# A change to a kernel

A Trainium2 kernel in raw Bass. Each change is traced through the code before it is run; then its result is given, and at the end why.

## The inputs

From the reference program:

~~~python
D_MODEL = 1024
BATCH = 1
SEQ = 256
DEPTH = 2
N_A_LAYERS = DEPTH // 2
N_B_LAYERS = DEPTH - N_A_LAYERS
S5_GROUP = 16
S5_GROUPS = D_MODEL // S5_GROUP
S5_STATE = 64
N_HEADS = 16
HEAD_DIM = D_MODEL // N_HEADS
MOBA_BLOCK = 256
MOBA_TOPK = 3
Q_CHUNK = 32
D_FF = 256 * ((8 * D_MODEL // 3 + 255) // 256)
EPS = 1e-6
NEG = -1e30
kernel_name = 'hybrid_s5_moba_macaron_yoco'
_drawn_inputs = setup_inputs
def setup_inputs(seed: int = 0) -> dict:
    key = jax.random.key(seed)
    ks = jax.random.split(key, 22)
    f32 = jnp.float32
    n_a, n_b = N_A_LAYERS, N_B_LAYERS
    G, P, GC = S5_GROUPS, S5_STATE, S5_GROUP
    def nrm(k, shape, scale):
        return jax.random.normal(k, shape, f32) * scale
    def gain(k, shape):
        return 1.0 + 0.02 * jax.random.normal(k, shape, f32)
    n_idx = jnp.arange(P, dtype=f32)
    return {
        'x': jax.random.normal(ks[0], (BATCH, SEQ, D_MODEL), f32),
        'ffn1_norm': gain(ks[1], (DEPTH, D_MODEL)),
        'ffn1_w_in': nrm(ks[2], (DEPTH, D_MODEL, 2 * D_FF), D_MODEL ** -0.5),
        'ffn1_w_out': nrm(ks[3], (DEPTH, D_FF, D_MODEL), D_FF ** -0.5),
        'mix_norm': gain(ks[4], (DEPTH, D_MODEL)),
        'ffn2_norm': gain(ks[5], (DEPTH, D_MODEL)),
        'ffn2_w_in': nrm(ks[6], (DEPTH, D_MODEL, 2 * D_FF), D_MODEL ** -0.5),
        'ffn2_w_out': nrm(ks[7], (DEPTH, D_FF, D_MODEL), D_FF ** -0.5),
        's5_a_re': -0.5 + 0.01 * jax.random.normal(ks[8], (n_a, G, P), f32),
        's5_a_im': math.pi * n_idx + 0.01 * jax.random.normal(ks[9], (n_a, G, P), f32),
        's5_b_re': nrm(ks[10], (n_a, G, P, GC), (2 * GC) ** -0.5),
        's5_b_im': nrm(ks[11], (n_a, G, P, GC), (2 * GC) ** -0.5),
        's5_c_re': nrm(ks[12], (n_a, G, GC, P), P ** -0.5),
        's5_c_im': nrm(ks[13], (n_a, G, GC, P), P ** -0.5),
        's5_d': nrm(ks[14], (n_a, D_MODEL), 1.0),
        's5_log_step': jax.random.uniform(ks[15], (n_a, G), f32, math.log(1e-3), math.log(1e-1)),
        's5_w_glu': nrm(ks[16], (n_a, D_MODEL, 2 * D_MODEL), D_MODEL ** -0.5),
        'kv_norm': gain(ks[17], (D_MODEL,)),
        'w_kv': nrm(ks[18], (D_MODEL, 2 * D_MODEL), D_MODEL ** -0.5),
        'w_q': nrm(ks[19], (n_b, D_MODEL, D_MODEL), D_MODEL ** -0.5),
        'w_o': nrm(ks[20], (n_b, D_MODEL, D_MODEL), D_MODEL ** -0.5),
        'final_norm': gain(ks[21], (D_MODEL,)),
    }
def setup_inputs(seed=0):
    import zlib
    import numpy as np
    out = dict(_drawn_inputs(seed))
    spreads = {}
    factors = {'ffn1_norm': 4.609,
     'mix_norm': 5.778,
     'ffn2_norm': 5.108,
     's5_a_re': 8.0,
     's5_b_re': 2.77,
     's5_b_im': 2.745,
     's5_c_re': 2.786,
     's5_c_im': 2.774,
     'kv_norm': 7.363,
     'final_norm': 2.751}
    for name, (base, spread) in spreads.items():
        noise = np.random.default_rng([zlib.crc32(name.encode()), seed]).standard_normal(out[name].shape)
        drawn = base * np.exp(spread * noise) if base else spread * noise
        out[name] = __import__('jax').numpy.asarray(drawn.astype(out[name].dtype))
    for name, factor in factors.items():
        out[name] = (out[name] * factor).astype(out[name].dtype)
    return out
~~~

## The kernel

This version passes the check below. Parts that the changes do not touch are left out, as marked.

~~~python
import math
from contextlib import ExitStack
import concourse.bass as bass
from concourse import mybir
ALU = mybir.AluOpType
ACT = mybir.ActivationFunctionType
F32 = mybir.dt.float32
F32R = mybir.dt.float32r
AX_X = mybir.AxisListType.X
P = 128
TOK = 256
TT = TOK // P
D = 1024
DT = D // P
FF = 2816
FT = FF // P
HEADS = 16
HD = D // HEADS
PAIRS = HEADS // 2
SW = P + TOK
EPS = 1e-6
S5_G, S5_J, S5_N = 64, 16, 64
GP = S5_G // 2
PPT = GP // DT
STEP = 4
CH = TOK // STEP
NB = 512
HB = NB // 2
KU = 2
UW = KU * NB
RAW = 6
WS = 4
LEAD = 3
SMALLS = 27
BD_STEPS = 11
NEG = -1e30
ROUND = 1.5 * 2.0 ** 23
TWO_PI = (6.28125, 0.0019350051879882812, 2.0 * math.pi - 6.28125 - 0.0019350051879882812)
PI_LOW = 3.1415925
PHASES = [
# ... lines 41 to 45 left out
WEIGHTS = ("in0", "out0", "glu", "in1", "out1", "k", "v", "in2", "out2", "q", "o", "in3", "out3")
X_OF = {2: [(2, 1)], 4: [(3, 0), (4, 1)], 8: [(5, 0)], 10: [(6, 0)]}
FINAL = 12
class Phase:
    def __init__(self, n, name, blocks, kt, xbuf):
        self.n, self.name, self.blocks, self.kt, self.xbuf = n, name, blocks, kt, xbuf
        self.upb = kt // KU
        self.units = blocks * self.upb
def plan():
    out, unit, block, drained, acts, hid, sq, xt, xs, kq = [], 0, 0, 0, 0, 0, 0, 0, 0, 0
# ... lines 56 to 58 left out
        p.drained0, p.kq0 = drained, kq
# ... lines 60 to 69 left out
def trunk(nc, io, out):
    phases = plan()
# ... lines 72 to 74 left out
    def sb(name, shape, dt=F32, where=None):
        return (where or ctx).enter_context(nc.sbuf_tensor(name, shape, dt))
    def sem(name):
        return ctx.enter_context(nc.semaphore(name))
    with ctx:
# ... lines 80 to 85 left out
        prod = sb("prod", [P, 2, TT, HB])
        act_out = sb("act_out", [P, TT, HB])
        ident = sb("ident", [P, P])
        gains = sb("gains", [P, 7, DT])
# ... lines 90 to 111 left out
            pr = sb("pr", [P, 2, 2, SW], F32, area)
            pt = sb("pt", [P, 2, 2, SW], F32, area)
        hid_hi = sb("hid_hi", [P, FT, TOK], F32R)
        hid_lo = sb("hid_lo", [P, FT, TOK], F32R)
# ... lines 116 to 133 left out
        q_sb = sb("q_sb", [P, DT, TOK])
        kq = sb("kq", [P, TT, NB])
        o_tok = sb("o_tok", [P, 2, TT, P])
        mn = sb("mn", [P, HEADS, TT])
        rsum = sb("rsum", [P, 2, 2 * TT])
        last_gain = sb("last_gain", [P, D])
        x_hi, x_lo = (x0_hi, x1_hi), (x0_lo, x1_lo)
        fin = sb("fin", [P, TT, D])
        ps = ctx.enter_context(nc.psum_tensor("ps", [P, 8, 512], F32))
        KT, TA, TB = 4, 6, 7
        HN_BANK = (4, 5, 6, 7)
        def bank(gb, tok):
            return 2 * ((gb + 1) % 2) + tok
        landed = [sem(f"landed{i}") for i in range(RAW)]
        hi_done = sem("hi_done")
        lo_done = sem("lo_done")
        unit_used = sem("unit_used")
        tok0_done = sem("tok0_done")
        drained = sem("drained")
        kq_drained = sem("kq_drained")
        act_ready = sem("act_ready")
        hid_turned = sem("hid_turned")
        hid_hi_done = sem("hid_hi_done")
        hid_ready = sem("hid_ready")
        x_in = [sem(f"x_in{c}") for c in range(DT // 2)]
        h_in = [sem(f"h_in{q}") for q in range(TT)]
# ... lines 160 to 165 left out
        h_turned = sem("h_turned")
        x_hi_done = sem("x_hi_done")
        x_ready = sem("x_ready")
        gain_in = sem("gain_in")
        s5_exp = sem("s5_exp")
# ... lines 171 to 188 left out
        kq_ready = sem("kq_ready")
# ... lines 190 to 206 left out
        bank_read = {}
# ... lines 208 to 222 left out
        turned = {nc_: i for i, nc_ in enumerate((n, c) for n in (2, 4, 8, 10) for c in range(DT // 2))}
        NORM = {0: 1, 5: 4, 6: 4, 7: 4, 3: 3, 9: 5, 11: 6}
# ... lines 225 to 227 left out
        def _(sp):
            def load(gu):
                p, v = units[gu]
                if gu >= RAW:
                    sp.wait_ge(lo_done, gu - RAW + 1)
                b, j = divmod(v, p.upb)
                sp.dma_start(raw[:, gu % RAW, :], io[WEIGHTS[p.n]][b, :, j * UW:j * UW + UW])\
                  .then_inc(landed[gu % RAW], 16)
            for c in range(DT // 2):
                sp.dma_start(xt[:, 2 * c:2 * c + 2, :], io["xt"][:, 2 * c:2 * c + 2, :])\
                  .then_inc(x_in[c], 16)
                load(c)
            for q in range(TT):
                sp.dma_start(h[:, q, :], io["x"][q, :, :]).then_inc(h_in[q], 16)
            for gu in range(DT // 2, len(units)):
                load(gu)
            for n in range(2):
                for q in range(TT):
                    cols = slice(NB * n, NB * n + NB)
                    sp.wait_ge(out_ready, TT * n + q + 1)
                    sp.dma_start(out[q, :, cols], fin[:, q, cols]).then_inc(out_sent, 16)
            sp.wait_ge(out_sent, 16 * 2 * TT)
        @block.gpsimd
        def _(pool):
            pool.memset(ident[:, :], 0.0).then_inc(pool_step, 1)
            pool.memset(mhalf[:, :], -0.5).then_inc(consts, 1)
            pool.wait_ge(pool_step, 1)
# ... lines 255 to 271 left out
            steps = [7]
            def link(ins):
                ins.then_inc(pool_step, 1)
                steps[0] += 1
                pool.wait_ge(pool_step, steps[0])
            def tt(o, a, b, op):
                link(pool.tensor_tensor(o, a, b, op))
            def ts(o, a, s1, s2, op0=ALU.mult, op1=ALU.add):
                link(pool.tensor_scalar(o, a, s1, s2, op0, op1))
            def inverse_rms(n):
                count, parts = sq_at[n]
                pool.wait_ge(sq_done, count)
                tt(ms[:, :], ss[:, :, 0], ss[:, :, 1], ALU.add)
                for c in range(2, parts):
                    tt(ms[:, :], ms[:, :], ss[:, :, c], ALU.add)
                ts(ms[:, :], ms[:, :], 1.0 / D, EPS)
                pool.tensor_tensor(rs[:, :], ms[:, :], mhalf[:, :], ALU.pow).then_inc(rs_ready, 1)
            (A_RE, A_IM, LS, DTM, XA, TH, KK, RR, COS, MAG, SIN, HALF, LR, LI, NR, DEN, FR, FI,
             T1, T2, PR, PI, QR, QI, MAG4, UR, UI) = range(27)
            def s(i):
                return sm[:, i, :]
            def cmul(o_r, o_i, a_r, a_i, b_r, b_i, t1, t2):
                tt(t1, a_r, b_r, ALU.mult)
                tt(t2, a_i, b_i, ALU.mult)
                tt(o_r, t1, t2, ALU.subtract)
                tt(t1, a_r, b_i, ALU.mult)
                tt(t2, a_i, b_r, ALU.mult)
                tt(o_i, t1, t2, ALU.add)
# ... lines 300 to 338 left out
            def wide(i):
                return s(i).unsqueeze(2).broadcast_to([P, GP, S5_J])
            def t(i):
                return tmp[:, i, :].rearrange("p (g j) -> p g j", j=S5_J)
# ... lines 343 to 358 left out
                def b(i):
                    return s(i).unsqueeze(2).broadcast_to([P, GP, w])
                def part(k):
                    a = tmp[:, 2 * k:2 * k + 2, :].rearrange("p a x -> p (a x)")[:, 0:GP * w]
                    return a.rearrange("p (g c) -> p g c", c=w)
# ... lines 364 to 369 left out
            made["s5"] = steps[0]
            pool.wait_ge(unit_used, phases[1].unit0 + phases[1].units)
            for d in range(DT):
                b = d % 2
# ... lines 374 to 406 left out
            inverse_rms(8)
            pool.wait_ge(unit_used, phases[8].unit0 + phases[8].units)
            for q0, c0, w in ((0, 0, P), (P, P, TOK)):
                pool.iota(dist[:, c0:c0 + w], [[1, w]], base=-q0, channel_multiplier=-1,
                          allow_small_or_imprecise_dtypes=True).then_inc(dist_ready, 1)
            pool.wait_ge(dist_ready, 2)
            for q0, c0, w in ((0, 0, P), (P, P, TOK)):
# ... lines 414 to 423 left out
        def _(act):
            act.dma_start(gains[:, :, :], io["gains"]).then_inc(par_in, 16)
            act.dma_start(skip[:, :], io["skip"]).then_inc(par_in, 16)
            act.dma_start(sm[:, 0, :], io["a_re"]).then_inc(s5_a_in, 16)
# ... lines 428 to 437 left out
            def split(gu):
                if gu >= len(units):
                    return
                act.wait_ge(landed[gu % RAW], 16 * (gu // RAW + 1))
                if gu >= WS:
                    act.wait_ge(unit_used, gu - WS + 1)
                act.activation(w_hi[:, gu % WS, :], raw[:, gu % RAW, :], ACT.Copy)\
                   .then_inc(hi_done, 1)
            def block_done(p, b, q):
                if q == 0:
                    act.wait_ge(tok0_done, p.block0 + b + 1)
                else:
                    act.wait_ge(unit_used, p.unit0 + (b + 1) * p.upb)
            def gate(p, b):
                for q in range(TT):
                    block_done(p, b, q)
                    if b == 0 and q == 0 and p.name == "in":
                        act.wait_ge(rs_ready, NORM[p.n])
                    if p.block0 + b > 0:
                        act.wait_ge(drained, p.drained0 + TT * (b - 1) + q + 1)
                    act.wait_ge(sq_done, tally["sq"])
                    if p.name == "in":
                        act.activation(act_out[:, q, :], ps[:, bank(p.block0 + b, q), 0:HB],
                                       ACT.Silu, scale=rs[:, q:q + 1]).then_inc(act_ready, 1)
                    else:
                        act.activation(act_out[:, q, :], ps[:, bank(p.block0 + b, q), HB:NB],
                                       ACT.Sigmoid).then_inc(act_ready, 1)
            def high_hidden(p, b):
                hb = p.hid0 + b
                act.wait_ge(hid_turned, hb + 1)
                act.activation(hid_hi[:, 2 * b:2 * b + 2, :].rearrange("p f x -> p (f x)"),
                               ps[:, KT + hb % 2, :], ACT.Copy).then_inc(hid_hi_done, 1)
            def squares(p, b, w):
                for q in range(TT):
                    act.wait_ge(drained, p.drained0 + TT * b + q + 1)
                    act.wait_ge(sq_done, tally["sq"])
                    tally["sq"] += 1
                    act.activation(act_out[:, q, :] if w == HB else
                                   act_out[:, :, :].rearrange("p q x -> p (q x)"),
                                   h[:, q, w * b:w * b + w], ACT.Square,
                                   accum_out=ss[:, q, b:b + 1]).then_inc(sq_done, 1)
            def high_x(n, c):
                act.wait_ge(h_turned, turned[n, c] + 1)
                for gain, buf in X_OF[n]:
                    for i in range(2):
                        d = 2 * c + i
                        act.activation(x_hi[buf][:, d, :],
                                       ps[:, TA + turned[n, c] % 2, i * TOK:i * TOK + TOK],
                                       ACT.Copy, scale=gains[:, gain, d:d + 1]).then_inc(x_hi_done, 1)
            def drain_kq(p, b):
                if b == 0:
                    act.wait_ge(rs_ready, NORM[p.n])
                for q in range(TT):
                    block_done(p, b, q)
                    if p.kq0 or b:
                        act.wait_ge(kq_turned, p.kq0 + TT * b)
                    act.activation(kq[:, q, :], ps[:, bank(p.block0 + b, q), :], ACT.Copy,
                                   scale=rs[:, q:q + 1]).then_inc(kq_drained, 1)
            def after(p, b, j):
                if p.name in ("in", "glu") and j == 0:
                    gate(p, b)
                if p.name == "in" and j == 2:
                    high_hidden(p, b)
                if p.name == "glu" and j == 1:
                    squares(p, b, HB)
                    high_x(p.n, b)
                if p.name in ("out", "o") and j == 0:
                    squares(p, b, NB)
                if p.n in (4, 8, 10) and j == 1:
                    for c in (2 * b, 2 * b + 1):
                        high_x(p.n, c)
                if p.name in ("k", "q") and j == 0:
                    drain_kq(p, b)
            def dense(n, chained=True):
                p = phases[n]
                for b in range(p.blocks):
                    for j in range(p.upb):
                        if b:
                            after(p, b - 1, j)
                        elif chained:
                            after(phases[n - 1], phases[n - 1].blocks - 1, j)
                        split(p.unit0 + b * p.upb + j + LEAD)
                        if n == 0 and b == 0 and j == 1:
                            s5_angles()
            def s5_angles():
                act.wait_ge(s5_small, 1)
                act.activation(sm[:, 9, :], sm[:, 4, :], ACT.Exp).then_inc(s5_exp, 1)
                act.activation(sm[:, 10, :], sm[:, 7, :], ACT.Sin).then_inc(s5_exp, 1)
                act.activation(sm[:, 11, :], sm[:, 7, :], ACT.Sin, scale=0.5).then_inc(s5_exp, 1)
            act.wait_ge(par_in, 32)
            for d in range(DT):
                if d % 2 == 0:
                    act.wait_ge(x_in[d // 2], 16)
                act.activation(x_hi[0][:, d, :], xt[:, d, :], ACT.Copy, scale=gains[:, 0, d:d + 1])\
                   .then_inc(x_hi_done, 1)
                if d == 1:
                    split(0)
# ... lines 535 to 551 left out
            def input_tile(d):
                act.wait_ge(hn_turned, d // 2 + 1)
                act.activation(u[:, d, :].rearrange("p (s c) -> p s c", c=CH),
                               ps[:, HN_BANK[d // 2], d % 2 * TOK:d % 2 * TOK + TOK]
                               .rearrange("p (c s) -> p s c", s=STEP),
                               ACT.Copy, scale=gains[:, 1, d:d + 1]).then_inc(u_ready, 1)
            def prep_copy(d):
                act.wait_ge(prep_done, d + 1)
                if d >= 2:
                    act.wait_ge(v_done, d - 1)
                for r, b in ((0, TA), (1, TB)):
                    act.activation(w2_t[:, d % 2, r, :, :].rearrange("p s x -> p (s x)"), ps[:, b, :],
                                   ACT.Copy).then_inc(prep_copied, 1)
            def k_copy(d):
                act.wait_ge(k_done, d + 1)
                if d >= 2:
                    act.wait_ge(y_done, d - 1)
                act.activation(k_t[:, d % 2, :, :].rearrange("p s x -> p (s x)"),
                               ps[:, TA, 0:P], ACT.Copy).then_inc(k_copied, 1)
            def gelu(d):
                act.wait_ge(y_done, d + 1)
                if d >= 2:
                    act.wait_ge(x_ready, DT + d - 1)
                act.activation(prod[:, 0, d % 2, :].rearrange("p (c s) -> p c s", s=STEP),
                               ps[:, 4 + d % 2, 0:TOK].rearrange("p (s c) -> p c s", c=CH),
                               ACT.Gelu_apprx_tanh).then_inc(z_ready, 1)
                act.wait_ge(z_ready, d + 1)
                act.activation(x_hi[0][:, d, :], prod[:, 0, d % 2, :], ACT.Copy).then_inc(x_hi_done, 1)
            prep_copy(0)
            for d in range(DT):
# ... lines 582 to 592 left out
            gelu(DT - 1)
            dense(2, False)
            dense(3)
            act.dma_start(last_gain[:, :], io["last_gain"].broadcast_to([P, D])).then_inc(gain_in, 16)
            for n in range(4, 10):
                dense(n)
            def exps(i):
                if i >= 2:
                    act.wait_ge(t_done, i - 1)
                for g in range(2):
                    for q, a, w in ((0, 0, P), (1, P, TOK)):
                        act.wait_ge(mn_ready, 4 * i + 2 * g + q + 1)
                        act.activation(pr[:, i % 2, g, a:a + w], sc[:, i % 2, g, a:a + w], ACT.Exp,
                                       scale=-1.0, bias=mn[:, 2 * i + g, q:q + 1]).then_inc(exp_done, 1)
            def pt_copy(i):
                act.wait_ge(t_done, i + 1)
                if i >= 2:
                    act.wait_ge(o_done, i - 1)
                for g in range(2):
                    act.activation(pt[:, i % 2, g, :], ps[:, 2 + g, 0:SW], ACT.Copy)\
                       .then_inc(pt_ready, 1)
            def high_o(i):
                act.wait_ge(o_turned, i + 1)
                act.activation(x_hi[1][:, i, :], ps[:, 5, 0:TOK], ACT.Copy).then_inc(x_hi_done, 1)
            exps(0)
            drain_kq(phases[9], 1)
            exps(1)
            for i in range(PAIRS + 2):
                if i < PAIRS:
                    pt_copy(i)
                if i + 2 < PAIRS:
                    exps(i + 2)
                if i >= 2:
                    high_o(i - 2)
            dense(10, False)
            dense(11)
            dense(12)
            squares(phases[12], 1, NB)
        @block.vector
        def _(dve):
            tally = {"x": 0, "step": 0}
            def link(ins):
                ins.then_inc(dve_step, 1)
                tally["step"] += 1
                dve.wait_ge(dve_step, tally["step"])
            def split(gu):
                if gu >= len(units):
                    return
                dve.wait_ge(hi_done, gu + 1)
                dve.tensor_tensor(w_lo[:, gu % WS, :], raw[:, gu % RAW, :],
                                  w_hi[:, gu % WS, :].bitcast(F32), ALU.subtract)\
                   .then_inc(lo_done, 1)
            def block_done(p, b, q):
                if q == 0:
                    dve.wait_ge(tok0_done, p.block0 + b + 1)
                else:
                    dve.wait_ge(unit_used, p.unit0 + (b + 1) * p.upb)
            def low_x(src, dst, d, gain=None):
                tally["x"] += 1
                dve.wait_ge(x_hi_done, tally["x"])
                if gain is None:
                    ins = dve.tensor_tensor(dst[1][:, d, :], src, dst[0][:, d, :].bitcast(F32),
                                            ALU.subtract)
                else:
                    ins = dve.scalar_tensor_tensor(dst[1][:, d, :], src, gains[:, gain, d:d + 1],
                                                   dst[0][:, d, :].bitcast(F32),
                                                   ALU.mult, ALU.subtract)
                ins.then_inc(x_ready, 1)
            def low_turned(n, c):
                dve.wait_ge(x_hi_done, tally["x"] + 2 * len(X_OF[n]))
                for gain, buf in X_OF[n]:
                    for i in range(2):
                        low_x(ps[:, TA + turned[n, c] % 2, i * TOK:i * TOK + TOK],
                              (x_hi[buf], x_lo[buf]), 2 * c + i, gain)
            def gated(p, b):
                for q in range(TT):
                    dve.wait_ge(act_ready, p.acts0 + TT * b + q + 1)
                    gb = p.block0 + b
                    if p.name == "in":
                        hb = p.hid0 + b
                        if hb >= 2:
                            dve.wait_ge(hid_turned, hb - 1)
                        dve.scalar_tensor_tensor(prod[:, hb % 2, q, :], ps[:, bank(gb, q), HB:NB],
                                                 rs[:, q:q + 1], act_out[:, q, :],
                                                 ALU.mult, ALU.mult).then_inc(drained, 1)
                    else:
                        cols = slice(HB * b, HB * b + HB)
                        link(dve.tensor_tensor(prod[:, 0, q, :], ps[:, bank(gb, q), 0:HB],
                                               act_out[:, q, :], ALU.mult))
                        dve.tensor_tensor(h[:, q, cols], h[:, q, cols], prod[:, 0, q, :], ALU.add)\
                           .then_inc(drained, 1)
            def low_hidden(p, b):
                hb = p.hid0 + b
                dve.wait_ge(hid_hi_done, hb + 1)
                dve.tensor_tensor(hid_lo[:, 2 * b:2 * b + 2, :].rearrange("p f x -> p (f x)"),
                                  ps[:, KT + hb % 2, :],
                                  hid_hi[:, 2 * b:2 * b + 2, :].rearrange("p f x -> p (f x)")
                                  .bitcast(F32), ALU.subtract).then_inc(hid_ready, 1)
            def residual(p, b):
                for q in range(TT):
                    block_done(p, b, q)
                    cols = slice(NB * b, NB * b + NB)
                    dve.scalar_tensor_tensor(h[:, q, cols], ps[:, bank(p.block0 + b, q), :],
                                             0.5 if p.name == "out" else 1.0, h[:, q, cols],
                                             ALU.mult, ALU.add).then_inc(drained, 1)
            def values(p, b):
                if b == 0:
                    dve.wait_ge(rs_ready, NORM[p.n])
                for q in range(TT):
                    block_done(p, b, q)
                    dve.tensor_scalar(v_sb[:, q, HEADS // 2 * b:HEADS // 2 * (b + 1), 0:HD],
                                      ps[:, bank(p.block0 + b, q), :]
                                      .rearrange("p (n x) -> p n x", x=HD),
                                      rs[:, q:q + 1], None, ALU.mult).then_inc(drained, 1)
            def turned_kq(p, b):
                for c in range(2):
                    t = p.kq0 + 2 * b + c
                    d = 4 * b + 2 * c
                    dve.wait_ge(kq_turned, t + 1)
                    dst = (k_sb if p.name == "k" else q_sb)[:, d:d + 2, :]
                    dve.tensor_scalar(dst.rearrange("p f x -> p (f x)"), ps[:, KT + c, :],
                                      1.0 if p.name == "k" else HD ** -0.5, None, ALU.mult)\
                       .then_inc(kq_ready, 1)
            def after(p, b, j):
                if p.name in ("in", "glu") and j == 0:
                    gated(p, b)
                if p.name == "in" and j == 2:
                    low_hidden(p, b)
                if p.name == "glu" and j == 1:
                    low_turned(p.n, b)
                if p.name in ("out", "o") and j == 0:
                    residual(p, b)
                if p.n in (4, 8, 10) and j == 1:
                    for c in (2 * b, 2 * b + 1):
                        low_turned(p.n, c)
                if p.name == "v" and j == 0:
                    values(p, b)
                if p.name in ("k", "q") and j == 1:
                    turned_kq(p, b)
            def score_banks(i):
                return (0, 1) if i % 2 else (6, 7)
            def bias_min(i):
                dve.wait_ge(s_done, i + 1)
# ... lines 736 to 738 left out
                for g in range(2):
                    n = 2 * i + g
                    for q, a, w in ((0, 0, P), (1, P, TOK)):
                        dve.tensor_tensor_reduce(out=sc[:, i % 2, g, a:a + w],
# ... lines 743 to 745 left out
                                                 accum_out=mn[:, n, q:q + 1]).then_inc(mn_ready, 1)
            def dense(n, chained=True):
                p = phases[n]
                for b in range(p.blocks):
                    for j in range(p.upb):
                        if b:
                            after(p, b - 1, j)
                        elif chained:
                            after(phases[n - 1], phases[n - 1].blocks - 1, j)
                        split(p.unit0 + b * p.upb + j + LEAD)
                        if n == 9 and b == 1 and j == 3:
                            bias_min(0)
# ... lines 758 to 771 left out
            for c in range(2):
                for q in range(TT):
                    dve.tensor_scalar(hn[:, q, NB * c:NB * c + NB], h[:, q, NB * c:NB * c + NB],
                                      rs[:, q:q + 1], None, ALU.mult).then_inc(hn_ready, 1)
            def table(t, d):
                return t[:, PPT * d:PPT * d + PPT, :].unsqueeze(2).broadcast_to([P, PPT, 2, CH])
            def wait_steps(n):
                tally["step"] += n
                dve.wait_ge(dve_step, tally["step"])
            def scan_tile(d):
# ... lines 782 to 792 left out
                dve.tensor_tensor(rot_in[:, :, 1, :], rot_a[:, :, 1, :], rot_b[:, :, 0, :],
                                  ALU.subtract).then_inc(dve_step, 1)
                wait_steps(2)
                dve.wait_ge(bd_ready, BD_STEPS * (d + 1))
# ... lines 797 to 808 left out
                dve.tensor_tensor(states[:, b, :, 0, :], rot_a[:, :, 0, :], rot_b[:, :, 1, :],
                                  ALU.subtract).then_inc(st_ready, 1)
                dve.tensor_tensor(states[:, b, :, 1, :], rot_a[:, :, 1, :], rot_b[:, :, 0, :],
                                  ALU.add).then_inc(st_ready, 1)
            def add_skip(d):
                dve.wait_ge(k_copied, d + 1)
                dve.scalar_tensor_tensor(k_t[:, d % 2, 0, :], eye[:, :], skip[:, d:d + 1],
                                         k_t[:, d % 2, 0, :], ALU.mult, ALU.add).then_inc(k_ready, 1)
            for d in range(DT + 2):
# ... lines 818 to 822 left out
                if d >= 2:
                    low_x(prod[:, 0, d % 2, :], (x_hi[0], x_lo[0]), d - 2)
            dense(2, False)
            for n in range(3, 10):
                dense(n)
            def normalise(i):
                dve.wait_ge(o_done, i + 1)
                if i >= 2:
                    dve.wait_ge(o_turned, i - 1)
                o = ps[:, 4, 0:2 * TT * (HD + 1)].rearrange("p (x c) -> p x c", c=HD + 1)
                link(dve.reciprocal(rsum[:, i % 2, :].unsqueeze(2), o[:, :, HD:HD + 1]))
                dve.tensor_tensor(o_tok[:, i % 2, :, :].rearrange("p q (g c) -> p (q g) c", g=2),
                                  o[:, :, 0:HD],
                                  rsum[:, i % 2, :].unsqueeze(2).broadcast_to([P, 2 * TT, HD]),
                                  ALU.mult).then_inc(o_ready, 1)
            bias_min(1)
            turned_kq(phases[9], 1)
            for i in range(PAIRS + 2):
                if i + 2 < PAIRS:
                    bias_min(i + 2)
                if 1 <= i <= PAIRS:
                    normalise(i - 1)
                if i >= 2:
                    low_x(ps[:, 5, 0:TOK], (x_hi[1], x_lo[1]), i - 2)
            dense(10, False)
            dense(11)
            dense(12)
            residual(phases[12], 1)
            dve.wait_ge(gain_in, 16)
            dve.wait_ge(rs_ready, 7)
            for n in range(2):
                for q in range(TT):
                    cols = slice(NB * n, NB * n + NB)
                    dve.scalar_tensor_tensor(fin[:, q, cols], h[:, q, cols], rs[:, q:q + 1],
                                             last_gain[:, cols], ALU.mult, ALU.mult)\
                       .then_inc(out_ready, 1)
        @block.tensor
        def _(pe):
            def mm(o, w, x, start, stop):
                return pe.matmul(o, w, x, start=start, stop=stop, skip_group_check=True)
            def turn_hidden(p, b):
                hb = p.hid0 + b
                pe.wait_ge(drained, p.drained0 + TT * (b + 1))
                if hb >= 2:
                    pe.wait_ge(hid_ready, hb - 1)
                if p.n == 7 and b < 2:
                    pe.wait_ge(kq_ready, 4)
                for f in range(2):
                    for q in range(TT):
                        last = pe.transpose(ps[:, KT + hb % 2, f * TOK + q * P:f * TOK + q * P + P],
                                            prod[:, hb % 2, q, f * P:f * P + P], ident[:, :])
                last.then_inc(hid_turned, 1)
            def turn_h(p, c):
                t = turned[p.n, c]
                if c >= 2 or p.n != 2:
                    before = (p.n, c - 2) if c >= 2 else ({4: 2, 8: 4, 10: 8}[p.n], c + 2)
                    pe.wait_ge(x_ready, bank_read[before])
                for i in range(2):
                    for q in range(TT):
                        d = 2 * c + i
                        last = pe.transpose(ps[:, TA + t % 2, i * TOK + q * P:i * TOK + q * P + P],
                                            h[:, q, d * P:d * P + P], ident[:, :])
                last.then_inc(h_turned, 1)
            def turn_kq(p, b):
                pe.wait_ge(kq_drained, p.kq0 + TT * (b + 1))
                for c in range(2):
                    t = p.kq0 + 2 * b + c
                    if t >= 2:
                        pe.wait_ge(kq_ready, t - 1)
                    for i in range(2):
                        for q in range(TT):
                            a = (2 * c + i) * P
                            last = pe.transpose(ps[:, KT + c, i * TOK + q * P:i * TOK + q * P + P],
                                                kq[:, q, a:a + P], ident[:, :])
                    last.then_inc(kq_turned, 1)
            def after(p, b, j):
                if p.name == "in" and j == 1:
                    turn_hidden(p, b)
                if p.name == "glu" and j == 0:
                    pe.wait_ge(drained, p.drained0 + TT * (b + 1))
                    turn_h(p, b)
                if p.n in (4, 8, 10) and j == 0:
                    pe.wait_ge(drained, p.drained0 + TT * (b + 1))
                    for c in (2 * b, 2 * b + 1):
                        turn_h(p, c)
                if p.name in ("k", "q") and j == 0:
                    turn_kq(p, b)
            def unit(p, b, j):
                gu = p.unit0 + b * p.upb + j
                gb = p.block0 + b
                hi, lo = (hid_hi, hid_lo) if p.name == "out" else (x_hi[p.xbuf], x_lo[p.xbuf])
                pe.wait_ge(lo_done, gu + 1)
                if p.name == "out" and b == 0:
                    pe.wait_ge(hid_ready, phases[p.n - 1].hid0 + j + 1)
                for q in range(TT):
                    if j == 0 and gb >= 2:
                        before, c = blocks[gb - 2]
                        if before.name in ("k", "q"):
                            pe.wait_ge(kq_drained, before.kq0 + TT * c + q + 1)
                        else:
                            pe.wait_ge(drained, before.drained0 + TT * c + q + 1)
                    o = ps[:, bank(gb, q), :]
                    for i in range(KU):
                        k = KU * j + i
                        if b == 0 and q == 0 and p.name not in ("out", "v"):
                            pe.wait_ge(x_ready, x_at[p.n, k])
                        x, xl = hi[:, k, q * P:q * P + P], lo[:, k, q * P:q * P + P]
                        a = slice(i * NB, i * NB + NB)
                        mm(o, x, w_hi[:, gu % WS, a], k == 0, False)
                        mm(o, x, w_lo[:, gu % WS, a], False, False)
                        last = mm(o, xl, w_hi[:, gu % WS, a], False, k == p.kt - 1)
                    if q == 0 and j == p.upb - 1:
                        last.then_inc(tok0_done, 1)
                last.then_inc(unit_used, 1)
            def dense(n, chained=True):
                p = phases[n]
                for b in range(p.blocks):
                    for j in range(p.upb):
                        unit(p, b, j)
                        if b:
                            after(p, b - 1, j)
                        elif chained:
                            after(phases[n - 1], phases[n - 1].blocks - 1, j)
                        if n == 9 and b == 1 and j >= 2:
                            scores(j - 2)
            def scores(i):
                pe.wait_ge(kq_ready, 4 + i // 2 + 1)
                if i == 1:
                    pe.wait_ge(kq_drained, phases[9].kq0 + TT)
                if i >= 2:
                    pe.wait_ge(mn_ready, 4 * (i - 1))
                for q, a, w in ((0, 0, P), (1, P, TOK)):
                    for g in range(2):
                        rows = slice(HD * g, HD * g + HD)
                        last = mm(ps[:, ((0, 1) if i % 2 else (6, 7))[g], a:a + w],
                                  q_sb[rows, i, q * P:q * P + P], k_sb[rows, i, 0:w], True, True)
                last.then_inc(s_done, 1)
            pe.wait_ge(consts, 2)
            dense(0, False)
            dense(1)
            def prepare(d):
# ... lines 964 to 970 left out
                for r, at in ((0, TA), (1, TB)):
                    for t in range(STEP):
                        last = pe.transpose(ps[:, at, t * P:t * P + P],
                                            w2_bd[:, b, r, t, :, :].rearrange("p g j -> p (g j)"),
                                            ident[:, :])
                last.then_inc(prep_done, 1)
            def prepare_k(d):
                b = d % 2
# ... lines 979 to 982 left out
                for g in range(PPT):
                    rows = slice(32 * g, 32 * g + 32)
                    for r in range(2):
                        last = mm(ps[rows, TA, 0:P], w2_bd[:, b, r, STEP - 1, g, :],
                                  c_bd[:, d % 3, r, g, 0:STEP, :].rearrange("p t j -> p (t j)"),
                                  r == 0, r == 1)
                last.then_inc(k_done, 1)
            def chunk_inputs(d):
                pe.wait_ge(prep_copied, 2 * d + 2)
                pe.wait_ge(u_ready, d + 1)
                if d >= 1:
                    pe.wait_ge(v_read, d)
                for r in range(2):
                    for t in range(STEP):
                        for g in range(PPT):
                            rows = slice(32 * g, 32 * g + 32)
                            last = mm(ps[:, g, r * CH:r * CH + CH], w2_t[rows, d % 2, r, t, :],
                                      u[rows, d, t * CH:t * CH + CH], t == 0, t == STEP - 1)
                last.then_inc(v_done, 1)
            def outputs(d):
                b = d % 2
# ... lines 1004 to 1014 left out
                for t in range(STEP):
                    for r in range(2):
                        for g in range(PPT):
                            rows = slice(32 * g, 32 * g + 32)
                            last = mm(ps[rows, 4 + b, t * CH + 1:t * CH + CH],
                                      c_bd[:, d % 3, r, g, t + 1, :],
                                      states[:, b, g, r, 0:CH - 1], False, r == 1)
                last.then_inc(y_done, 1)
            prepare(0)
            for d in range(DT):
# ... lines 1025 to 1027 left out
                for q in range(TT):
                    a = d % 2 * TOK + q * P
                    last = pe.transpose(ps[:, HN_BANK[d // 2], a:a + P], hn[:, q, d * P:d * P + P],
                                        ident[:, :])
                if d % 2:
                    last.then_inc(hn_turned, 1)
            chunk_inputs(0)
            prepare_k(0)
            prepare(1)
            prepare_k(1)
            for d in range(DT):
# ... lines 1039 to 1042 left out
                outputs(d)
                if d + 2 < DT:
                    prepare_k(d + 2)
            dense(2, False)
            for n in range(3, 10):
                dense(n)
            def turn_probs(i):
                pe.wait_ge(exp_done, 4 * (i + 1))
                if i == 0:
                    pe.wait_ge(kq_drained, phases[9].kq0 + 2 * TT)
                else:
                    pe.wait_ge(pt_ready, 2 * i)
                for g in range(2):
                    for a in range(3):
                        last = pe.transpose(ps[:, 2 + g, a * P:a * P + P],
                                            pr[:, i % 2, g, a * P:a * P + P], ident[:, :])
                last.then_inc(t_done, 1)
            def head_output(i):
                pe.wait_ge(pt_ready, 2 * (i + 1))
                if i == 0:
                    pe.wait_ge(kq_ready, 8)
                    pe.wait_ge(v_ones, 1)
                else:
                    pe.wait_ge(o_ready, i)
                for g in range(2):
                    for q in range(TT):
                        a = (2 * q + g) * (HD + 1)
                        for c in range(q + 1):
                            last = mm(ps[:, 4, a:a + HD + 1], pt[:, i % 2, g, (q + c) * P:(q + c + 1) * P],
                                      v_sb[:, c, 2 * i + g, :], c == 0, c == q)
                last.then_inc(o_done, 1)
            def turn_output(i):
                pe.wait_ge(o_ready, i + 1)
                if i == 0:
                    pe.wait_ge(kq_ready, 8)
                else:
                    pe.wait_ge(x_ready, x_at[10, i - 1])
                for q in range(TT):
                    last = pe.transpose(ps[:, 5, q * P:q * P + P], o_tok[:, i % 2, q, :], ident[:, :])
                last.then_inc(o_turned, 1)
            turn_kq(phases[9], 1)
            for i in range(PAIRS + 2):
                if i + 2 < PAIRS:
                    scores(i + 2)
                if i < PAIRS:
                    turn_probs(i)
                if 1 <= i <= PAIRS:
                    head_output(i - 1)
                if i >= 2:
                    turn_output(i - 2)
            dense(10, False)
            dense(11)
            dense(12)
def kernel(**inputs):
# ... lines 1097 to 1100 left out
    x = {k: _np.asarray(v) for k, v in inputs.items()}
    def stream(w, halves):
        r, c = w.shape
        if halves:
            w = w.reshape(r // P, P, 2, c // NB, HB).transpose(3, 1, 0, 2, 4)
        else:
            w = w.reshape(r // P, P, c // NB, NB).transpose(2, 1, 0, 3)
        return _np.ascontiguousarray(w.reshape(w.shape[0], P, -1))
    def tiles(v):
        return _np.ascontiguousarray(_np.moveaxis(v.reshape(v.shape[:-1] + (DT, P)), -1, 0))
    def states(v):
        v = v.reshape((GP, 2 * S5_N) + v.shape[2:])
        return _np.ascontiguousarray(_np.moveaxis(v, 1, 0).reshape(P, -1))
# ... lines 1114 to 1116 left out
        "gains": tiles(_np.stack([x["ffn1_norm"][0], x["mix_norm"][0], x["ffn2_norm"][0],
                                  x["kv_norm"], x["ffn1_norm"][1], x["mix_norm"][1],
                                  x["ffn2_norm"][1]])),
# ... lines 1120 to 1134 left out
    io = {k: nc.dram_tensor(f"in_{k}", a.shape, _mybir.dt.from_np(a.dtype), kind="ExternalInput").ap()
          for k, a in arrays.items()}
    out = nc.dram_tensor("out_x", (TT, P, D), F32, kind="ExternalOutput").ap()
# ... lines 1138 to 1142 left out
~~~

## The check

Each version is built for the chip and then run in the instruction-level simulator with its race detector on. The run must end, and the outputs must be finite and agree with the reference within bounds. A version can fail by a data race, a semaphore race, a deadlock, NaN or inf, wrong values, a read of memory that it has not written, or a refusal by the build. The simulator fills memory that was never written with NaN and refuses most reads of bytes that still belong to an earlier tile.

## Change 1, to the kernel above

~~~diff
--- before.py
+++ after.py
@@ -8,6 +8,7 @@
 F32R = mybir.dt.float32r
 AX_X = mybir.AxisListType.X
 P = 128
+HP = P // 2
 TOK = 256
 TT = TOK // P
 D = 1024
@@ -144,6 +145,10 @@
         HN_BANK = (4, 5, 6, 7)
         def bank(gb, tok):
             return 2 * ((gb + 1) % 2) + tok
+        def halves(a):
+            return a.rearrange("p (b h x) -> p b h x", h=2, x=HP)
+        def turned_halves(at, col, w):
+            return ps[:, at:at + 2, col:col + w].rearrange("p h (b x) -> p b h x", x=HP)
         landed = [sem(f"landed{i}") for i in range(RAW)]
         hi_done = sem("hi_done")
         lo_done = sem("lo_done")
@@ -465,8 +470,9 @@
             def high_hidden(p, b):
                 hb = p.hid0 + b
                 act.wait_ge(hid_turned, hb + 1)
-                act.activation(hid_hi[:, 2 * b:2 * b + 2, :].rearrange("p f x -> p (f x)"),
-                               ps[:, KT + hb % 2, :], ACT.Copy).then_inc(hid_hi_done, 1)
+                act.activation(halves(hid_hi[:, 2 * b:2 * b + 2, :].rearrange("p f x -> p (f x)")),
+                               turned_halves(KT, HB * (hb % 2), HB), ACT.Copy)\
+                   .then_inc(hid_hi_done, 1)
             def squares(p, b, w):
                 for q in range(TT):
                     act.wait_ge(drained, p.drained0 + TT * b + q + 1)
@@ -481,8 +487,8 @@
                 for gain, buf in X_OF[n]:
                     for i in range(2):
                         d = 2 * c + i
-                        act.activation(x_hi[buf][:, d, :],
-                                       ps[:, TA + turned[n, c] % 2, i * TOK:i * TOK + TOK],
+                        act.activation(halves(x_hi[buf][:, d, :]),
+                                       turned_halves(TA, HB * (turned[n, c] % 2) + P * i, P),
                                        ACT.Copy, scale=gains[:, gain, d:d + 1]).then_inc(x_hi_done, 1)
             def drain_kq(p, b):
                 if b == 0:
@@ -609,11 +615,12 @@
                 if i >= 2:
                     act.wait_ge(o_done, i - 1)
                 for g in range(2):
-                    act.activation(pt[:, i % 2, g, :], ps[:, 2 + g, 0:SW], ACT.Copy)\
+                    act.activation(halves(pt[:, i % 2, g, :]), turned_halves(2, SW // 2 * g, SW // 2),
+                                   ACT.Copy)\
                        .then_inc(pt_ready, 1)
             def high_o(i):
                 act.wait_ge(o_turned, i + 1)
-                act.activation(x_hi[1][:, i, :], ps[:, 5, 0:TOK], ACT.Copy).then_inc(x_hi_done, 1)
+                act.activation(halves(x_hi[1][:, i, :]), turned_halves(4, NB - P, P), ACT.Copy).then_inc(x_hi_done, 1)
             exps(0)
             drain_kq(phases[9], 1)
             exps(1)
@@ -647,23 +654,28 @@
                     dve.wait_ge(tok0_done, p.block0 + b + 1)
                 else:
                     dve.wait_ge(unit_used, p.unit0 + (b + 1) * p.upb)
-            def low_x(src, dst, d, gain=None):
+            def low_x(src, dst, d, gain=None, by_halves=False):
                 tally["x"] += 1
                 dve.wait_ge(x_hi_done, tally["x"])
+                lo, hi = dst[1][:, d, :], dst[0][:, d, :].bitcast(F32)
+                if by_halves:
+                    lo, hi = halves(lo), halves(hi)
                 if gain is None:
-                    ins = dve.tensor_tensor(dst[1][:, d, :], src, dst[0][:, d, :].bitcast(F32),
-                                            ALU.subtract)
+                    ins = dve.tensor_tensor(lo, src, hi, ALU.subtract)
+                elif by_halves:
+                    for q in range(TT):
+                        ins = dve.scalar_tensor_tensor(lo[:, q], src[:, q], gains[:, gain, d:d + 1],
+                                                       hi[:, q], ALU.mult, ALU.subtract)
                 else:
-                    ins = dve.scalar_tensor_tensor(dst[1][:, d, :], src, gains[:, gain, d:d + 1],
-                                                   dst[0][:, d, :].bitcast(F32),
+                    ins = dve.scalar_tensor_tensor(lo, src, gains[:, gain, d:d + 1], hi,
                                                    ALU.mult, ALU.subtract)
                 ins.then_inc(x_ready, 1)
             def low_turned(n, c):
                 dve.wait_ge(x_hi_done, tally["x"] + 2 * len(X_OF[n]))
                 for gain, buf in X_OF[n]:
                     for i in range(2):
-                        low_x(ps[:, TA + turned[n, c] % 2, i * TOK:i * TOK + TOK],
-                              (x_hi[buf], x_lo[buf]), 2 * c + i, gain)
+                        low_x(turned_halves(TA, HB * (turned[n, c] % 2) + P * i, P),
+                              (x_hi[buf], x_lo[buf]), 2 * c + i, gain, True)
             def gated(p, b):
                 for q in range(TT):
                     dve.wait_ge(act_ready, p.acts0 + TT * b + q + 1)
@@ -684,10 +696,10 @@
             def low_hidden(p, b):
                 hb = p.hid0 + b
                 dve.wait_ge(hid_hi_done, hb + 1)
-                dve.tensor_tensor(hid_lo[:, 2 * b:2 * b + 2, :].rearrange("p f x -> p (f x)"),
-                                  ps[:, KT + hb % 2, :],
-                                  hid_hi[:, 2 * b:2 * b + 2, :].rearrange("p f x -> p (f x)")
-                                  .bitcast(F32), ALU.subtract).then_inc(hid_ready, 1)
+                dve.tensor_tensor(halves(hid_lo[:, 2 * b:2 * b + 2, :].rearrange("p f x -> p (f x)")),
+                                  turned_halves(KT, HB * (hb % 2), HB),
+                                  halves(hid_hi[:, 2 * b:2 * b + 2, :].rearrange("p f x -> p (f x)")
+                                         .bitcast(F32)), ALU.subtract).then_inc(hid_ready, 1)
             def residual(p, b):
                 for q in range(TT):
                     block_done(p, b, q)
@@ -710,7 +722,8 @@
                     d = 4 * b + 2 * c
                     dve.wait_ge(kq_turned, t + 1)
                     dst = (k_sb if p.name == "k" else q_sb)[:, d:d + 2, :]
-                    dve.tensor_scalar(dst.rearrange("p f x -> p (f x)"), ps[:, KT + c, :],
+                    dve.tensor_scalar(halves(dst.rearrange("p f x -> p (f x)")),
+                                      turned_halves(KT, HB * c, HB),
                                       1.0 if p.name == "k" else HD ** -0.5, None, ALU.mult)\
                        .then_inc(kq_ready, 1)
             def after(p, b, j):
@@ -843,7 +856,7 @@
                 if 1 <= i <= PAIRS:
                     normalise(i - 1)
                 if i >= 2:
-                    low_x(ps[:, 5, 0:TOK], (x_hi[1], x_lo[1]), i - 2)
+                    low_x(turned_halves(4, NB - P, P), (x_hi[1], x_lo[1]), i - 2, None, True)
             dense(10, False)
             dense(11)
             dense(12)
@@ -860,6 +873,11 @@
         def _(pe):
             def mm(o, w, x, start, stop):
                 return pe.matmul(o, w, x, start=start, stop=stop, skip_group_check=True)
+            def turn(at, col, src):
+                for r in range(2):
+                    rows = slice(HP * r, HP * r + HP)
+                    last = pe.transpose(ps[:, at + r, col:col + HP], src[rows, :], ident[rows, rows])
+                return last
             def turn_hidden(p, b):
                 hb = p.hid0 + b
                 pe.wait_ge(drained, p.drained0 + TT * (b + 1))
@@ -869,8 +887,8 @@
                     pe.wait_ge(kq_ready, 4)
                 for f in range(2):
                     for q in range(TT):
-                        last = pe.transpose(ps[:, KT + hb % 2, f * TOK + q * P:f * TOK + q * P + P],
-                                            prod[:, hb % 2, q, f * P:f * P + P], ident[:, :])
+                        last = turn(KT, HB * (hb % 2) + (2 * f + q) * HP,
+                                    prod[:, hb % 2, q, f * P:f * P + P])
                 last.then_inc(hid_turned, 1)
             def turn_h(p, c):
                 t = turned[p.n, c]
@@ -880,8 +898,7 @@
                 for i in range(2):
                     for q in range(TT):
                         d = 2 * c + i
-                        last = pe.transpose(ps[:, TA + t % 2, i * TOK + q * P:i * TOK + q * P + P],
-                                            h[:, q, d * P:d * P + P], ident[:, :])
+                        last = turn(TA, HB * (t % 2) + (2 * i + q) * HP, h[:, q, d * P:d * P + P])
                 last.then_inc(h_turned, 1)
             def turn_kq(p, b):
                 pe.wait_ge(kq_drained, p.kq0 + TT * (b + 1))
@@ -892,8 +909,7 @@
                     for i in range(2):
                         for q in range(TT):
                             a = (2 * c + i) * P
-                            last = pe.transpose(ps[:, KT + c, i * TOK + q * P:i * TOK + q * P + P],
-                                                kq[:, q, a:a + P], ident[:, :])
+                            last = turn(KT, HB * c + (2 * i + q) * HP, kq[:, q, a:a + P])
                     last.then_inc(kq_turned, 1)
             def after(p, b, j):
                 if p.name == "in" and j == 1:
@@ -1054,8 +1070,7 @@
                     pe.wait_ge(pt_ready, 2 * i)
                 for g in range(2):
                     for a in range(3):
-                        last = pe.transpose(ps[:, 2 + g, a * P:a * P + P],
-                                            pr[:, i % 2, g, a * P:a * P + P], ident[:, :])
+                        last = turn(2, SW // 2 * g + a * HP, pr[:, i % 2, g, a * P:a * P + P])
                 last.then_inc(t_done, 1)
             def head_output(i):
                 pe.wait_ge(pt_ready, 2 * (i + 1))
@@ -1078,7 +1093,7 @@
                 else:
                     pe.wait_ge(x_ready, x_at[10, i - 1])
                 for q in range(TT):
-                    last = pe.transpose(ps[:, 5, q * P:q * P + P], o_tok[:, i % 2, q, :], ident[:, :])
+                    last = turn(4, NB - P + q * HP, o_tok[:, i % 2, q, :])
                 last.then_inc(o_turned, 1)
             turn_kq(phases[9], 1)
             for i in range(PAIRS + 2):
~~~

### Trace

1. Inventory of the hunks, in order.
- `HP = 64`, a constant.
- `halves` views a flat run as (b, h, x). `turned_halves(at, col, w)` views banks `at` and `at+1`, columns col..col+w.
- `high_hidden` (ACT): source was bank `KT + hb % 2`; now banks 4 and 5, columns 256*(hb%2)..+256.
- `high_x` (ACT): banks 6 and 7, columns 256*(t%2)+128*i..+128.
- `pt_copy` (ACT): banks 2 and 3, columns 192*g..+192.
- `high_o` (ACT): banks 4 and 5, columns 384..511.
- `low_x`, `low_turned`, `low_hidden`, `turned_kq`, low_x for pairs (DVE): the same new sources. The gained form is split over q, and only the last instruction increments `x_ready`.
- `turn` (PE): two transposes of 64 rows, r=0 into bank `at`, r=1 into `at+1`. It is used by `turn_hidden`, `turn_h`, `turn_kq`, `turn_probs`, `turn_output`.
- No wait or increment count is altered.

2. Do the indices carry the right values? For `turn(KT, 256*(hb%2) + (2f+q)*64, src)`, r=0 puts source rows 0..63 at bank 4, r=1 puts rows 64..127 at bank 5, each [128, 64]. The reader walks b, then h, then x, so output column b*128 + h*64 + x takes bank 4+h, column col+b*64+x. With b = 2f+q that is f*256 + q*128 + token, the old layout. For `pt_copy` w=192, so b=3 and `halves` of 384 gives 3*2*64. For `high_x` w=128, so b=2, equal to TT in the q loop. Values and bounds agree.

3. Are the operands legal? `src[64:128, :]` and `ident[64:128, 64:128]` start on the same partition, 64, with K=64, and the output is 128 partitions by 64. The two row tiles r=0 and r=1 go to different banks. The Trainium skill's PSUM page says different row tiles may not write one bank at the same time, and `at + r` respects that within and between the calls. Reads of PSUM carry three free dims (b, h, x); the `scalar_tensor_tensor` is cut to two by `lo[:, q]`. Only one PSUM tensor enters each DVE instruction. No refusal is visible in the printed lines.

4. `turn_hidden`: hb and hb-1 now share banks 4 and 5. Can PE write hb=1 while hb=0 is read? PE waits `drained >= p.drained0 + TT*(b+1)`. That count comes from `gated(p, 1)`, issued by DVE at j==0 of the next block, behind `low_hidden(p, 0)` at j==2 of the current one. `low_hidden(0)` itself waits `hid_hi_done`, so ACT's read is over. VectorE is a strict FIFO on the skill's account, so drained for block 1 follows the read of block 0. A middle block behaves alike, and so does the last. This use is ordered, although the `hid_ready, hb-1` wait no longer covers it alone.

5. `turn_h` in phase 2 (glu): c=b, one call per block. `pe.wait_ge(drained, p.drained0 + TT*(b+1))` for b=1 follows DVE's `gated(p,1)`, which lies behind `low_turned(2,0)` at j==1. That read waits for ACT's `high_x` through `x_hi_done`. Ordered too.

6. `turn_h` in phase 4: after block b=0 PE runs `for c in (2*b, 2*b+1): turn_h(p, c)`. `turned[4,0] = 4` and `turned[4,1] = 5`. The old banks were 6 for c=0 and 7 for c=1. Now c=0 writes banks 6 and 7 at columns 0..255, c=1 writes banks 6 and 7 at columns 256..511. Between the two calls, what does PE wait for? For c=1 `before = ({4: 2,...}[4], 3) = (2, 3)`, so the wait is on `x_ready` for a tile of phase 2, long met. The one other wait, `drained`, stands before both calls.

7. What do the readers do? After c=0 PE does `last.then_inc(h_turned, 1)`, taking it to 5. ACT's `high_x(4, 0)` waits `h_turned >= turned[4,0] + 1 = 5` and starts reading banks 6 and 7, columns 0..255, on all 128 partitions. PE is at that time transposing c=1 into banks 6 and 7 on all 128 partitions. ACT then does not wait for h_turned 6 until its own `high_x(4,1)`. Could an earlier ACT wait imply c=1 is done? ACT reaches `high_x` at j==1 behind `split`, which waits on `landed` and `unit_used` up to gu-WS+1. With LEAD=3 and WS=4 the split at j==0 needs only units before that block's j==0 unit. PE issues unit(4,1,0) and then the two turns, so nothing there follows c=1. The accesses are unordered.

8. Does it matter that the columns are disjoint? The skill's PSUM page says two engines on one bank and quadrant collide at any address, disjoint columns included, with PSUM_COLLISION and wrong reads. Both sides cover all four quadrants. DVE's `low_turned(4,0)` follows `x_hi_done` alone, so it too can meet PE's c=1 writes.

9. `turn_kq` in phase 5: t=0 then t=1, where `if t >= 2` skips the wait. After t=0, `kq_turned` is 1, and DVE's `turned_kq` c=0 may read banks 4 and 5 while PE writes c=1 there. For t=2 the wait is `kq_ready >= 1`, which leaves the c=1 read open. This is a second conflict of the same kind.

10. Attention: `turn_output(i-2)` now writes bank 4, columns 384..511, and waits only `o_ready` i-1 and `x_ready` (for the first pair `kq_ready` 8 in its place). In the same trip `head_output(i-1)` has just incremented `o_done`, so `normalise(i-1)` may be reading bank 4. ACT's `high_o` read of bank 4 likewise has no order against the next `head_output`. A third place.

11. `turn_probs`: both g are written before `t_done`, and PE waits `pt_ready >= 2*i` before the next pair, so banks 2 and 3 hold no overlap. The un-incremented q=0 instruction in `low_x` stands in front of the q=1 one on the same FIFO, whose increment follows it.

12. Weighing: values, shapes and waits that can be met point to no deadlock and no refusal. The deciding fact is that the old double buffer by bank became a double buffer by column inside shared banks, with the waits unaltered. The first place met is phase 4's c=1 transposes against ACT's `high_x(4,0)`, unordered on every schedule. The forecast is a data race in the form of a PSUM bank conflict. `unit`'s left-out lines do not bear on it.

Verdict before the run: it fails with a data race (chance of passing: 5 in 100).

### Result

The version failed with a data race.

~~~text
PsumBankConflict: PSUM bank conflict (core 0): Activation READ(ps) and the earlier PE WRITE(ps) both use PSUM bank 6, partitions 0-31, and nothing orders them: the earlier instruction is PE instruction #2663 and engine Activation is only synchronized with PE instructions through #2656.
Prior Instruction I-7620 :  PE Matmult out=[dt.float32@ps_set+3520:[[4096, 128], [1, 64]]] in=[dt.float32@ident_set:[[128, 64], [1, 64]], dt.float32@h_set+1408:[[2048, 64], [1, 128]]] start_tensor_calc=True stop_tensor_calc=True is_transpose=True tile_size=(64, 128) tile_position=(0, 0) 
Current Instruction I-2091 : ACT Activation wait:S[h_turned]>=5 out=[dt.float32r@x0_hi_set:[[2048, 128], [1, 256]]] in=[dt.float32@ps_set+3072:[[4096, 128], [64, 2], [512, 2], [1, 64]], 0, dt.float32@gains_set+24:[[56, 128], [1, 1]], 0] func=ActivationFunctionType.Copy  update:S[x_hi_done]++1
~~~

## Trying a fix

Step 7 found this fault: PE #2663, at ps_set+3520 and h_set+1408, is a bank 6 half of `turn_h` c=1, while ACT's `h_turned >= 5` covers PE only through #2656, c=0's last. Steps 9 and 10 name the slips in `turn_kq` and attention, also mended.

~~~diff
--- before.py
+++ after.py
@@ -893,6 +893,6 @@
             def turn_h(p, c):
                 t = turned[p.n, c]
-                if c >= 2 or p.n != 2:
-                    before = (p.n, c - 2) if c >= 2 else ({4: 2, 8: 4, 10: 8}[p.n], c + 2)
+                if c or p.n != 2:
+                    before = (p.n, c - 1) if c else ({4: 2, 8: 4, 10: 8}[p.n], DT // 2 - 1)
                     pe.wait_ge(x_ready, bank_read[before])
                 for i in range(2):
@@ -905,6 +905,6 @@
                 for c in range(2):
                     t = p.kq0 + 2 * b + c
-                    if t >= 2:
-                        pe.wait_ge(kq_ready, t - 1)
+                    if t >= 1:
+                        pe.wait_ge(kq_ready, t)
                     for i in range(2):
                         for q in range(TT):
@@ -1080,4 +1080,6 @@
                 else:
                     pe.wait_ge(o_ready, i)
+                if i >= 2:
+                    pe.wait_ge(x_ready, x_at[10, i - 2])
                 for g in range(2):
                     for q in range(TT):
@@ -1088,5 +1090,5 @@
                 last.then_inc(o_done, 1)
             def turn_output(i):
-                pe.wait_ge(o_ready, i + 1)
+                pe.wait_ge(o_ready, min(i + 2, PAIRS))
                 if i == 0:
                     pe.wait_ge(kq_ready, 8)
~~~

Each turn now waits for the final read of the previous one, and `head_output` and `turn_output` wait for each other's readers of bank 4. The awaited DVE work needs only PE work issued earlier, so no cycle appears. The `min` caps the last pair at 8 increments. The risks are that the left-out code likely fills `bank_read` for every (n, c), that another shared bank goes unnoticed, and that a hidden view or build fault shows. Passing is the likelier end. Chance of passing: 82 in 100.

The patched version passed the check.

The pass confirms that the added waits are enough for the check; the patched version was not run on a chip. The patch cures the fault and keeps the halved transposes, but gives up the overlap that `turn_h`, `turn_kq` and `turn_output` could have with other reads of their banks. No run tested the `turn_kq` and attention hunks alone. The forecast's guess at left-out lines, that `bank_read` holds every entry, met no failure; the counts it holds are not printed, so that each marks the last read of its turn is inferred. `turn_hidden` still leans on `drained`; `hid_ready, hb` would state its order.

## Why change 1 failed

The Trainium skill's PSUM page gives the rule: accesses by two engines to one bank and quadrant must be ordered, even at disjoint columns. It measured such collisions, with wrong reads, so on a chip this read could return wrong data. In the original kernel `TA + t % 2` gave successive turns different banks, so `bank_read` of two turns back was enough to guard reuse.

The trace in hindsight. Steps 6 and 7 decided it, and step 8 gave the rule.

One claim in step 9 is false: that for t=2 the wait "leaves the c=1 read open". In phase 5, PE reaches `turn_kq(p, 1)` after the next phase's first unit, whose `pe.wait_ge(lo_done, gu + 1)` needs a split that DVE issues after `turned_kq(p, 0)`. In phase 9, `turn_kq` waits for `kq_drained` from `drain_kq(phases[9], 1)`. ACT issues that after `exps(0)`, which waits on `mn_ready` from `bias_min(0)`, and DVE issues `bias_min(0)` after `turned_kq(p, 0)`. That read is closed in both phases. The new `kq_ready, t` wait at c=0 of the second block therefore repeats an order already there.

Step 9's other conflict, c=0's read against c=1's writes, stands by the code, and so does step 10's on bank 4. No run reported either; the patched version orders both.

Step 12 is wrong to speak of left-out lines in `unit`: that function is printed whole.

To carry over. When a change moves a PSUM double buffer from separate banks to columns of shared banks, check every reader on another engine, by bank and quadrant, against every write that now shares its bank, since a wait for the reuse two turns back may no longer suffice alone.
